# A change to a kernel

A Trainium2 kernel in raw Bass. Each change is traced through the code before it is run; then its result is given, and at the end why.

## The inputs

From the reference program:

~~~python
D_MODEL = 1024
BATCH = 1
SEQ = 256
DEPTH = 2
HEAD_DIM = 64
MOBA_HEADS = 8
MOBA_BLOCK = 256
MOBA_TOPK = 3
SB_HEADS = 8
MLA_HEADS = 8
MLA_Q_LORA = 256
MLA_KV_LORA = 128
MLA_NOPE = 64
MLA_ROPE = 32
MLA_V = 64
MLA_QK = MLA_NOPE + MLA_ROPE
ROPE_THETA = 500000.0
PARTIAL_ROT = HEAD_DIM // 4
Q_BLOCK = 128
D_FF = 2816
N_BRANCH = 3
BRANCH_W = 512
N_SUB = 3
EPS = 1e-6
MOBA_W = MOBA_HEADS * HEAD_DIM
SB_W = SB_HEADS * HEAD_DIM
SPLIT_1 = 3 * MOBA_W
SPLIT_2 = SPLIT_1 + 3 * SB_W
SPLIT_3 = SPLIT_2 + MLA_Q_LORA
SPLIT_4 = SPLIT_3 + MLA_KV_LORA
SPLIT_5 = SPLIT_4 + MLA_ROPE
N_IN = SPLIT_5 + N_BRANCH * D_MODEL
CHUNK = 64
N_MIXERS = 2
N_LAYERS_A = (DEPTH + 1) // 2
N_LAYERS_B = DEPTH // 2
A_HEADS = 8
A_HEAD_DIM = 64
A_V_DIM = 2 * A_HEAD_DIM
T5_BUCKETS = 32
T5_MAX_DIST = 1024
B_HEADS = 16
B_HEAD_DIM = D_MODEL // B_HEADS
LEFT_CHUNKS = 8
BAND = (LEFT_CHUNKS + 1) * CHUNK
MAX_REL = 256
N_EXPERTS = 16
N_GROUPS = 4
E_PER_GROUP = N_EXPERTS // N_GROUPS
TOPK_GROUPS = 1
def setup_inputs(seed=0):
    out = dict(first_inputs(seed))
    for name, value in second_inputs(seed + 1).items():
        if name != "x":
            out[name + "_2"] = value
    return out
def setup_inputs(seed=0):
    import zlib
    import numpy as np
    out = dict(_drawn_inputs(seed))
    spreads = {}
    factors = {'mla_q_norm': 3.23,
     'ada_b_2': 4.241,
     'norm_mix_g_2': 8.0,
     'norm_ffn_g_2': 3.979,
     't5_bias_2': 3.646,
     'a_q_gain_2': 8.0,
     'a_k_gain_2': 8.0,
     'a_lambda_2': 3.836,
     'a_subln_g_2': 8.0,
     'b_q_gain_2': 8.0,
     'b_k_gain_2': 8.0,
     'b_rel_bias_2': 8.0}
    for name, (base, spread) in spreads.items():
        noise = np.random.default_rng([zlib.crc32(name.encode()), seed]).standard_normal(out[name].shape)
        drawn = base * np.exp(spread * noise) if base else spread * noise
        out[name] = __import__('jax').numpy.asarray(drawn.astype(out[name].dtype))
    for name, factor in factors.items():
        out[name] = (out[name] * factor).astype(out[name].dtype)
    return out
~~~

## The kernel

This version passes the check below. Parts that the changes do not touch are left out, as marked.

~~~python
from contextlib import ExitStack
import math
import numpy as np
import concourse.bass as bass
from concourse import mybir
F32 = mybir.dt.float32
F32R = mybir.dt.float32r
ACT = mybir.ActivationFunctionType
ALU = mybir.AluOpType
AX = mybir.AxisListType.X
P = 128
S = 256
NT = S // P
D = 1024
KT = D // P
# ... lines 16 to 20 left out
QL, KVL, ROPE, NOPE = 256, 128, 32, 64
QK_C = NOPE + ROPE
ROT = HD // 4
THETA = 500000.0
EXP, EF = 16, 512
# ... lines 26 to 29 left out
BLK = 256
CW = 2048
STAGES = 6
PARTS = 3
NVEC = DEPTH * 9 + DEPTH * 6
N_ADA = NVEC * 4
NSUB = DEPTH * 3 + DEPTH * 2
FFN_BLOCKS = FF // BLK
MOE_BLOCKS = EXP * EF // BLK
# ... lines 39 to 58 left out
def make_plan():
# ... lines 60 to 78 left out
    at = dict.fromkeys(kinds, 0)
    at["n"] = N_ADA
    plan = []
    for step in steps:
        plan.append((step, dict(at)))
        kind = step[0]
        uses = {
# ... lines 86 to 94 left out
            "diff": dict(sc=16, mx=16, pr=16, u=8, ov=8), "route": dict(u=2, th=1),
        }
        if kind == "ffn":
            nb = step[2]
            used = dict(n=3 * nb, u=nb + 2, th=nb, tf=2, hid=nb)
            if step[3]:
                used.update(u=MOE_TURNS, th=MOE_HIGHS)
        elif kind == "soft":
            h = 16 if step[1] == "band" else 8
            used = dict(sc=h, mx=h, pr=h, u=h, ov=h)
        elif kind == "backT":
            used = dict(u=4, th=4, tf=4) if step[1] == "subln" else dict(u=4, th=4)
        else:
            used = uses[kind]
        for name, c in used.items():
# ... lines 110 to 125 stand in the diff
def build(nc, wstream, xin, const_in, vec_in, bgate_in, lam_in, rbias_in, t5_in, t5hot_in, rel_in, rw_in, out):
    plan = make_plan()
    n_chunks = plan[-1][1]["n"]
    assert n_chunks % STAGES == 0 and N_ADA % STAGES == 0 and N_ADA % PARTS == 0
    loc = {step: base for step, base in plan}
    with ExitStack() as ctx:
        def sb(name, shape, dt=F32):
            return ctx.enter_context(nc.sbuf_tensor(name, shape, dt))
        def sem(name):
            return ctx.enter_context(nc.semaphore(name))
        stage = sb("stage", [P, STAGES, CW])
        w_hi = sb("w_hi", [P, PARTS, CW], F32R)
        w_lo = sb("w_lo", [P, PARTS, CW], F32R)
        x = sb("x_tok", [P, NT, D])
        tok = sb("tok", [P, NT, D])
        hT_hi = sb("hT_hi", [P, KT, S], F32R)
        hT_lo = sb("hT_lo", [P, KT, S], F32R)
        proj_at = nc.sbuf_base
# ... lines 144 to 153 stand in the diff
        tf = sb("tf", [P, 2, 512])
        prob = tok[:, :, 512:896]
        probT = pair[:].rearrange("p a t c -> p a (t c)")[:, :, 0:384]
# ... lines 157 to 164 stand in the diff
        c_act = sb("c_act", [P, 2 * KT])
        c_tmp = sb("c_tmp", [P, 2 * KT])
        ss = sb("ss", [P, 64])
        rs = sb("rs", [P, 64])
        mhalf = sb("mhalf", [P, 64])
        nmax = sb("nmax", [P, 2, 2])
# ... lines 171 to 174 left out
        rw = sb("rw", [P, KT * EXP])
        rw_hi = sb("rw_hi", [P, KT * EXP], F32R)
        rw_lo = sb("rw_lo", [P, KT * EXP], F32R)
        rbias = sb("rbias", [P, EXP])
        gates = sb("gates", [P, NT, EXP])
        rank = sb("rank", [P, NT, EXP])
# ... lines 181 to 188 left out
        gu = ctx.enter_context(nc.psum_tensor("gu", [P, 2, 512], F32))
        tr = ctx.enter_context(nc.psum_tensor("tr", [P, 2, 512], F32))
        landed = [sem(f"landed{i}") for i in range(STAGES)]
        chunk_ready = sem("chunk_ready")
        hi_ready = sem("hi_ready")
        pe_used = sem("pe_used")
        tr_full = sem("tr_full")
        tr_free = sem("tr_free")
        th_ready = sem("th_ready")
        tf_ready = sem("tf_ready")
        sg_ready = sem("sg_ready")
        hid_ready = sem("hid_ready")
# ... lines 201 to 234 left out
        pick_ready = sem("pick_ready")
# ... lines 236 to 245 left out
        def cst(name):
            return const[:, CONST[name][0]:CONST[name][1]]
# ... lines 248 to 252 left out
        def _(sp):
# ... lines 254 to 257 left out
            with sp.Fori(1, n_chunks // STAGES) as i:
                for s in range(STAGES):
                    sp.wait_ge(chunk_ready, i * STAGES + (s + 1 - STAGES))
# ... lines 261 to 309 left out
        def _(act):
            ups = 0
            def hi(n, i=0, rounds=1):
                act.wait_ge(landed[n % STAGES], 16 * (n // STAGES + 1) + 16 * rounds * i)
                act.wait_ge(pe_used, n - N_ADA + 1 + STAGES * rounds * i)
                act.activation(w_hi[:, n % PARTS, :], stage[:, n % STAGES, :], ACT.Copy).then_inc(hi_ready, 1)
# ... lines 316 to 325 left out
            act.activation(c_tmp[:], vec[:, 0:2 * KT], ACT.Exp, scale=-1.0).then_inc(c_exp, 1)
            act.activation(rw_hi[:], rw[:], ACT.Copy).then_inc(rwhi_ready, 1)
            act.wait_ge(t5_mm, 1)
            act.activation(t5row, tr[0:8, 0, :], ACT.Copy).then_inc(t5_sb, 1)
# ... lines 330 to 338 left out
            def take_hi(b, rounds, dst, plain, width=512):
                for r in range(rounds):
                    if plain:
                        act.wait_ge(tr_full, b["u"] + r + 1)
# ... lines 343 to 348 left out
                    act.activation(d, src[:, 0:w], ACT.Copy).then_inc(th_ready, 1)
            def ffn(b, nb):
                peeled, turns = block_order(nb)
                n0, u0, g0 = b["n"], b["u"] + 0, b["hid"]
                def silu(g, i=0):
                    act.wait_ge(pe_used, n_b(g) - N_ADA + 1 + PARTS + STAGES * i)
                    if not isinstance(i, int) or g >= 1:
                        act.wait_ge(hid_ready, g0 + g + 2 * i)
                    act.activation(pair[:, 0], gu[:, :, 0:BLK], ACT.Silu).then_inc(sg_ready, 1)
                def n_b(g):
                    return n0 + 1 if g == 0 else n0 + 3 * g
                def turn_hi(g, u, i=0):
                    act.wait_ge(tr_full, u + 1 + 2 * i)
                    if not isinstance(i, int) or g >= 1:
                        act.wait_ge(pe_used, n0 + 3 * g + 1 - N_ADA + 1 + PARTS + STAGES * i)
                    act.activation(hid_hi, tr[:, u % 2, :], ACT.Copy).then_inc(th_ready, 1)
                def block_(g, i=0):
                    hi(n0 + 3 * g - 1, i)
                    silu(g - 1, i)
                    hi(n0 + 3 * g, i)
                    hi(n0 + 3 * g + 1, i)
                    turn_hi(g - 1, u_of(g - 1), i)
                def u_of(g):
                    return u0 + 2 + g
                for g in range(1, 1 + peeled):
                    block_(g)
                with act.Fori(0, turns) as i:
                    block_(1 + peeled, i)
                    block_(2 + peeled, i)
                silu(nb - 1)
                hi(n0 + 3 * nb - 1)
                turn_hi(nb - 1, u_of(nb - 1))
# ... lines 381 to 424 stand in the diff
                    act.wait_ge(m_ready, b["mx"] + a + 1)
                    s = (b["sc"] + a) % 2
                    for q, (lo, w) in enumerate(((0, 128), (128, 256))):
                        ins = act.activation(prob[:, s, lo:lo + w], prob[:, s, lo:lo + w], ACT.Exp,
                                             bias=nmax[:, s, q:q + 1], accum_out=rsum[:, s, q:q + 1])
                    ins.then_inc(p_ready, 1)
            ahead(N_ADA)
            for step, b in plan:
                kind = step[0]
                if kind == "norm":
                    k = step[1]
                    act.wait_ge(x_ready, k) if k else act.wait_ge(mod_ready, 1)
                    squares(b, [(x[:, t, :], D) for t in range(NT)])
                    take_hi(b, 4, hT_hi, False)
                elif kind == "ffn" and not step[3]:
                    ffn(b, step[2])
                elif kind == "ffn":
                    l = (step[1] - 3 * DEPTH) // 2
                    act.wait_ge(count_ready, l + 1)
                    most = act.value_load(fullest_i[0:1, 0:1], min_val=0, max_val=S)
                    with act.If(most <= P):
# ... lines 446 to 451 stand in the diff
                    for t in range(NT):
                        ins = act.activation(tok[:, 1, :], acc[:, 2 * t:2 * t + 2, :].rearrange("p a c -> p (a c)"),
                                             ACT.Square, scale=D ** -0.5, accum_out=ss[:, t:t + 1])
                        if t < NT - 1:
                            own(ins)
                    ins.then_inc(rs_req, 1)
                elif kind == "proj":
                    blocks = step[1]
                    def evac(j):
                        act.wait_ge(pe_used, b["n"] + 2 * j + 2 - N_ADA + PARTS)
                        w = 512 if j < 6 else PROJ_W - 6 * 512
                        act.activation(proj[:, :, 512 * j:512 * j + w], acc[:, 2 * (j % 2):2 * (j % 2) + 2, 0:w],
                                       ACT.Copy).then_inc(ev_ready, 1)
                    for j in range(blocks):
                        if j:
                            hi(b["n"] + 2 * j)
# ... lines 468 to 501 left out
                elif kind == "mla_up":
                    n = b["n"]
                    q_out = acc[:].rearrange("p (t a) c -> p t (a c)", t=NT)
                    act.wait_ge(pe_used, n + 1 - N_ADA + PARTS)
                    act.activation(proj[:, :, MQ:MQ + NH * QK_C], q_out[:, :, 0:NH * QK_C], ACT.Copy).then_inc(ev_ready, 1)
                    act.wait_ge(pe_used, n + 2 - N_ADA + PARTS)
# ... lines 508 to 516 left out
                elif kind == "merge":
# ... lines 518 to 524 left out
                    act.wait_ge(tr_free, b["u"] + 2)
# ... lines 526 to 533 left out
                    for j in range(6):
# ... lines 535 to 540 left out
                        if j % 2 == 0:
                            for r in range(2):
                                u = b["u"] + j + r
                                act.wait_ge(tr_full, u + 1)
                                d = yT_hi[:, 2 * r:2 * r + 2, :].rearrange("p a s -> p (a s)")
                                act.activation(d, tr[:, u % 2, :], ACT.Copy).then_inc(th_ready, 1)
# ... lines 547 to 561 left out
                elif kind == "out_norm":
                    act.wait_ge(o_free, b["ov"])
                    act.activation(tok[:], proj[:, :, 0:D], ACT.Square, scale=128 ** -0.5).then_inc(sq_ready, 1)
                elif kind == "route":
                    act.wait_ge(tr_full, b["u"] + 1)
                    act.activation(rt[:, 0, :], tr[:, b["u"] % 2, 0:NT * EXP], ACT.Exp, scale=-1.0).then_inc(th_ready, 1)
        @block.vector
        def _(dve):
            ups = 0
            turn, per_turn = 0, 0
            def own(ins):
# ... lines 573 to 575 left out
                dve.wait_ge(dve_up, ups + per_turn * turn)
            def lo(n, i=0, rounds=1):
                dve.wait_ge(hi_ready, n - N_ADA + 1 + STAGES * rounds * i)
                dve.tensor_tensor(w_lo[:, n % PARTS, :], stage[:, n % STAGES, :], w_hi[:, n % PARTS, :].bitcast(F32),
                                  ALU.subtract).then_inc(chunk_ready, 1)
# ... lines 581 to 586 left out
            def take_lo(b, rounds, dst_hi, dst_lo, cols=None, width=(512, 512, 512, 512)):
                def rest(r):
                    dve.wait_ge(th_ready, b["th"] + r + 1)
                    w = width[r]
                    src = tf[:, (b["tf"] + r) % 2, 0:w] if cols else tr[:, (b["u"] + r) % 2, 0:w]
                    dve.tensor_tensor(flat(dst_lo[:, 2 * r:2 * r + w // S, :]), src,
                                      flat(dst_hi[:, 2 * r:2 * r + w // S, :]).bitcast(F32),
                                      ALU.subtract).then_inc(tr_free, 1)
                for r in range(rounds):
                    if cols:
                        dve.wait_ge(tr_full, b["u"] + r + 1)
# ... lines 598 to 608 left out
            def gate_row(b, k, u, between=None):
                dve.wait_ge(tr_free, u + 2)
# ... lines 611 to 615 left out
                for r in range(2):
                    dve.wait_ge(tr_full, u + r + 1)
                    dve.tensor_copy(tok[:, 0, r * 512:(r + 1) * 512], tr[:, (u + r) % 2, :]).then_inc(tr_free, 1)
            dve.nop().then_inc(tr_free, 2)
            dve.nop().then_inc(ada_out, 1)
# ... lines 621 to 635 left out
            for lo_turn, hi_turn, c0 in ((0, first_turns, 0), (first_turns, NVEC // 6, KT)):
                with dve.Fori(lo_turn, hi_turn) as i:
                    base = ups
                    turn, per_turn = i - lo_turn, 24
                    for q in range(6):
                        dve.wait_ge(ada_sum, 6 * i + q + 1)
                        for kp in range(4):
# ... lines 643 to 645 left out
                            for j in range(2):
# ... lines 647 to 655 left out
                                else:
                                    ins.then_inc(chunk_ready, 1)
                                    dve.wait_ge(chunk_ready, 24 * i + n + 1)
# ... lines 659 to 664 left out
                turn, per_turn = 0, 0
# ... lines 666 to 676 left out
            def ffn(b, k, nb, moe):
                peeled, turns = block_order(nb)
                n0, g0, th0, u0 = b["n"], b["hid"], b["th"], b["u"] + 2
                sg, hid = pair[:, 0], pair[:, 1]
                def silu(g, i=0, expert=None):
                    dve.wait_ge(sg_ready, g0 + g + 1 + 2 * i)
# ... lines 683 to 690 left out
                    ins.then_inc(hid_ready, 1)
                def turn_lo(g, i=0):
                    dve.wait_ge(th_ready, th0 + g + 1 + 2 * i)
                    dve.tensor_tensor(hid_lo, tr[:, (u0 + g) % 2, :], hid_hi.bitcast(F32),
                                      ALU.subtract).then_inc(tr_free, 1)
                def block_(g, i=0):
                    lo(n0 + 3 * g - 1, i)
                    silu(g - 1, i)
                    lo(n0 + 3 * g, i)
                    lo(n0 + 3 * g + 1, i)
# ... lines 701 to 703 left out
                    block_(g)
                with dve.Fori(0, turns) as i:
                    block_(1 + peeled, i)
                    block_(2 + peeled, i)
                silu(nb - 1)
                lo(n0 + 3 * nb - 1)
# ... lines 710 to 761 stand in the diff
                    u = b["u"] + 2 + r
                    dve.wait_ge(tr_full, u + 1)
# ... lines 764 to 775 stand in the diff
                ahead(n0 + 3 * MOE_BLOCKS)
            def soft_max_in(b, a, mask, scale):
                s = a % 2
                dve.wait_ge(s_full, b["sc"] + a + 1)
                dve.scalar_tensor_tensor(prob[:, s, :], gu[:, s, 0:384], scale, cst(mask),
# ... lines 781 to 784 left out
            def turn_prob(b, h):
                dve.wait_ge(tr_full, b["u"] + h + 1)
                if h >= 2:
                    dve.wait_ge(o_full, b["ov"] + h - 1)
                dve.tensor_copy(probT[:, h % 2, :], tr[:, (b["u"] + h) % 2, 0:384]).then_inc(tr_free, 1)
# ... lines 790 to 800 left out
            for step, b in plan:
                kind = step[0]
                if kind == "norm":
# ... lines 804 to 808 left out
                    take_lo(b, 4, hT_hi, hT_lo,
# ... lines 810 to 812 left out
                elif kind == "ffn":
                    l = (step[1] - 3 * DEPTH) // 2
                    dve.wait_ge(count_ready, l + 1)
                    most = dve.value_load(fullest_i[0:1, 0:1], min_val=0, max_val=S)
                    with dve.If(most <= P):
# ... lines 818 to 825 stand in the diff
                    if k < 6:
                        dve.wait_ge(rs_done, b["req"] + 1)
                    else:
                        dve.wait_ge(pe_used, b["n"] - N_ADA + PARTS)
                    for t in range(NT):
# ... lines 831 to 843 left out
                elif kind == "rope_p":
                    dve.wait_ge(ev_ready, b["ev"])
                    half = ROT // 2
# ... lines 847 to 853 left out
                    dve.nop().then_inc(src_ready, 1)
                elif kind == "rope_m":
                    dve.wait_ge(ev_ready, b["ev"])
                    half = ROPE // 2
# ... lines 858 to 867 left out
                    dve.nop().then_inc(src_ready, 1)
                elif kind == "qkT":
                    rounds = 4 if step[1] == "pairs" else 8
                    rows = QK_C if step[1] == "mla" else P
                    for r in range(rounds):
                        u = b["u"] + r
                        dve.wait_ge(tr_full, u + 1)
                        dst, src = flat(qk[0:rows, 2 * r:2 * r + 2, :]), tr[0:rows, u % 2, :]
                        if step[1] != "wide":
                            dve.tensor_copy(dst, src).then_inc(tr_free, 1)
                        elif r < 4:
                            dve.tensor_scalar(dst, src, col(step[4] + "_q", 0), HD ** -0.5,
                                              ALU.mult, ALU.mult).then_inc(tr_free, 1)
                        else:
                            dve.tensor_scalar(dst, src, col(step[4] + "_k", 0), None, ALU.mult).then_inc(tr_free, 1)
# ... lines 883 to 980 left out
                elif kind == "merge":
                    l = step[1]
                    flat4 = pair[:].rearrange("p a t c -> p a (t c)")
                    def finish(j):
                        n = b["n"] + 3 * j
                        dve.wait_ge(e_ready, b["mg"] + j + 1)
                        dve.wait_ge(pe_used, n + 3 - N_ADA + PARTS)
                        half = tok[:, :, 512 * (j % 2):512 * (j % 2) + 512]
                        br = acc[:, 2 * (j % 2):2 * (j % 2) + 2, :]
                        if j < 2:
                            dve.tensor_tensor(half, flat4, br, ALU.mult).then_inc(mg_ready, 1)
                        else:
                            own(dve.tensor_tensor(flat4, flat4, br, ALU.mult))
                            dve.tensor_tensor(half, half, flat4, ALU.add).then_inc(mg_ready, 1)
                    for j in range(6):
# ... lines 996 to 1001 left out
                        if j % 2 == 0:
                            for r in range(2):
                                dve.wait_ge(th_ready, b["th"] + j + r + 1)
                                dve.tensor_tensor(flat(yT_lo[:, 2 * r:2 * r + 2, :]), tr[:, (b["u"] + j + r) % 2, :],
                                                  flat(yT_hi[:, 2 * r:2 * r + 2, :]).bitcast(F32),
                                                  ALU.subtract).then_inc(tr_free, 1)
                        dve.wait_ge(pe_used, n + 2 - N_ADA + PARTS)
# ... lines 1009 to 1012 left out
                        dve.tensor_tensor(flat4, gu[:], bias, ALU.add).then_inc(z_ready, 1)
# ... lines 1014 to 1047 left out
                elif kind == "route":
# ... lines 1049 to 1056 left out
                    dve.wait_ge(th_ready, b["th"] + 1)
                    dve.tensor_scalar(sc, sc, 1.0, None, ALU.add).then_inc(tr_free, 1)
                    dve.wait_ge(tr_free, b["u"] + 1 + 2)
# ... lines 1060 to 1069 left out
                    last = small[:, 8:16].unsqueeze(2)
# ... lines 1071 to 1091 left out
                    dve.nop().then_inc(sent_ready, 1)
# ... lines 1093 to 1097 left out
                    dve.wait_ge(tr_full, u + 1)
# ... lines 1099 to 1101 left out
                    dve.tensor_scalar(rank_f, rank_f, -1.0, None, ALU.add).then_inc(tr_free, 1)
                    dve.tensor_copy(fullest_i[:], fullest[:]).then_inc(count_ready, 1)
        @block.tensor
        def _(pe):
            def mm3(dst, l_hi, l_lo, r_hi, r_lo, start, stop):
                pe.matmul(dst, l_hi, r_hi, start=start, stop=False, skip_group_check=True)
                pe.matmul(dst, l_hi, r_lo, start=False, stop=False, skip_group_check=True)
                return pe.matmul(dst, l_lo, r_hi, start=False, stop=stop, skip_group_check=True)
            def chunk_wait(n, i=0, rounds=1):
                pe.wait_ge(chunk_ready, n + 1 + STAGES * rounds * i)
            def columns(n, dst, k0, kts, first, last, width=512, src=(hT_hi, hT_lo), i=0, pitch=512):
                chunk_wait(n, i)
# ... lines 1114 to 1119 left out
                ins.then_inc(pe_used, 1)
            def rows(n, lhs, first, last, i=0, rounds=1):
                chunk_wait(n, i, rounds)
                s = n % PARTS
                for k in range(2):
                    for t in range(NT):
                        l_hi, l_lo = lhs(k, t)
                        for h in range(2):
                            c = slice(k * D + h * 512, k * D + (h + 1) * 512)
                            ins = mm3(acc[:, 2 * t + h, :], l_hi, l_lo, w_hi[:, s, c], w_lo[:, s, c],
                                      first and k == 0, last and k == 1)
                ins.then_inc(pe_used, 1)
            def turn(u, srcs, i=0, per=0):
                pe.wait_ge(tr_free, u + 1 + per * i)
                for j, src in enumerate(srcs):
                    rows_ = src.shape[-1]
                    ins = pe.transpose(tr[0:rows_, u % 2, j * P:(j + 1) * P], src, ident)
                ins.then_inc(tr_full, 1)
            def gate_row(b, u):
                for r in range(2):
                    pe.wait_ge(tf_ready, b["tf"] + r + 1)
                    pe.wait_ge(tr_free, u + r + 1)
                    pe.matmul(tr[:, (u + r) % 2, :], ones, tf[:, (b["tf"] + r) % 2, :], start=True,
                              stop=True).then_inc(tr_full, 1)
            def ffn(b, nb):
                peeled, turns = block_order(nb)
                n0, u0, g0 = b["n"], b["u"] + 2, b["hid"]
                def up(n, half, g, i=0):
                    if half == 0:
                        pe.wait_ge(hid_ready, g0 + g + 2 * i)
                    columns(n, lambda t: gu[:, t, :], 4 * half, 4, half == 0, half == 1, i=i)
                def turn_hidden(g, i=0):
                    hid = pair[:, 1]
                    pe.wait_ge(hid_ready, g0 + g + 1 + 2 * i)
                    turn(u0 + g, [hid[:, t, k * P:(k + 1) * P] for k in range(2) for t in range(NT)], i, 2)
                def down(n, g, first=False, last=False, i=0):
                    pe.wait_ge(tr_free, u0 + g + 1 + 2 + 2 * i)
                    rows(n, lambda k, t: tuple(v[:, (2 * k + t) * P:(2 * k + t + 1) * P] for v in (hid_hi, hid_lo)),
                         first, last, i)
                def block_(g, i=0):
                    up(n0 + 3 * g - 1, 0, g, i)
                    turn_hidden(g - 1, i)
                    up(n0 + 3 * g, 1, g, i)
                    down(n0 + 3 * g + 1, g - 1, isinstance(i, int) and g == 1, False, i)
                pe.wait_ge(tr_free, b["u"] + 2)
                up(n0, 0, 0)
                up(n0 + 1, 1, 0)
                gate_row(b, b["u"])
                for g in range(1, 1 + peeled):
                    block_(g)
                with pe.Fori(0, turns) as i:
                    block_(1 + peeled, i)
                    block_(2 + peeled, i)
                turn_hidden(nb - 1)
# ... lines 1174 to 1243 stand in the diff
                if h >= 2:
                    pe.wait_ge(o_free, b["ov"] + h - 1)
                o = acc[:, h % 2, :]
                small_mm(o[:, 0:width], pT[:, 0:128], v(0))
                small_mm(o[:, P:P + width], pT[:, 128:256], v(0), True, False)
                small_mm(o[:, P:P + width], pT[:, 256:384], v(1), False, True).then_inc(o_full, 1)
            pe.nop().then_inc(pe_used, PARTS)
            pe.nop().then_inc(ada_sum, 2)
            pe.wait_ge(ld, 16 * 8)
            pe.matmul(tr[0:8, 0, :], t5[:], t5hot, start=True, stop=True).then_inc(t5_mm, 1)
            with pe.Fori(0, NVEC // 6) as i:
                for q in range(6):
                    pe.wait_ge(chunk_ready, 24 * i + 4 * q + 4)
                    if q == 0:
                        pe.wait_ge(ada_out, i + 1)
                    for j in range(KT):
# ... lines 1260 to 1263 left out
            for step, b in plan:
                kind = step[0]
                if kind == "norm":
                    pe.wait_ge(src_ready, b["src"] + 1)
                    for r in range(4):
                        turn(b["u"] + r, [tok[:, t, (2 * r + k) * P:(2 * r + k + 1) * P] for k in range(2) for t in range(NT)])
                elif kind == "ffn" and not step[3]:
                    ffn(b, step[2])
                elif kind == "ffn":
                    l = (step[1] - 3 * DEPTH) // 2
                    pe.wait_ge(count_ready, l + 1)
                    most = pe.value_load(fullest_i[0:1, 0:1], min_val=0, max_val=S)
                    with pe.If(most <= P):
# ... lines 1277 to 1282 stand in the diff
                    for j in range(step[1]):
                        if j >= 2:
                            pe.wait_ge(ev_ready, b["ev"] + j - 1)
                        w = 512 if j < 6 else PROJ_W - 6 * 512
                        for half in range(2):
                            columns(b["n"] + 2 * j + half, lambda t: acc[:, 2 * (j % 2) + t, 0:w], 4 * half, 4,
                                    half == 0, half == 1, w)
                elif kind == "qkT":
# ... lines 1291 to 1296 left out
                    for r in range(nq):
                        turn(b["u"] + r, [proj[:, t, c:c + w] for c in cols[2 * r:2 * r + 2] for t in range(NT)])
                elif kind in ("soft", "diff", "stick"):
# ... lines 1300 to 1307 left out
                    def scores(a):
# ... lines 1309 to 1311 left out
                        if a == 0:
                            pe.wait_ge(tr_free, b["u"] + 2)
# ... lines 1314 to 1325 left out
                    def scores_T(a):
                        q, k = head(a)
                        s = gu[:, a % 2, :]
                        if a == 0:
                            pe.wait_ge(tr_free, b["u"] + 2)
# ... lines 1331 to 1333 left out
                        small_mm(s[:, 256:384], k[:, P:S], q[:, P:S]).then_inc(s_full, 1)
# ... lines 1335 to 1358 left out
                    else:
# ... lines 1360 to 1362 left out
                        def finish(h):
# ... lines 1364 to 1371 left out
                            pe.wait_ge(tr_free, b["u"] + h + 1 + 2)
# ... lines 1373 to 1392 left out
                elif kind == "mla_up":
                    n = b["n"]
                    pe.wait_ge(tr_free, b["u"] + 2)
                    pe.wait_ge(o_free, b["ov"])
                    wide = acc[:].rearrange("p (t a) c -> p t a c", t=NT)
                    chunk_wait(n)
# ... lines 1399 to 1405 left out
                    ins.then_inc(pe_used, 1)
                    chunk_wait(n + 1)
# ... lines 1408 to 1414 left out
                    ins.then_inc(pe_used, 1)
                elif kind == "merge":
                    pe.wait_ge(o_free, b["ov"])
                    for j in range(6):
# ... lines 1419 to 1429 left out
                        pe.wait_ge(tr_free, b["u"] + 2 * (j // 2 + 1) + 2)
# ... lines 1431 to 1438 left out
                elif kind == "out":
                    pe.wait_ge(tr_free, b["u"] + 2)
# ... lines 1441 to 1445 left out
                elif kind == "route":
                    pe.wait_ge(rw_ready, 1)
                    pe.wait_ge(tr_free, b["u"] + 2)
# ... lines 1449 to 1453 left out
                    ins.then_inc(tr_full, 1)
                    l = step[1]
                    pe.wait_ge(sent_ready, l + 1)
                    pe.wait_ge(tr_free, b["u"] + 2)
# ... lines 1458 to 1463 left out
                    ins.then_inc(tr_full, 1)
# ... lines 1465 to 1474 left out
    put("slots", np.tile(r, (P, 1)))
# ... lines 1476 to 1486 left out
    put("rank", np.tile(np.arange(EXP, 0, -1), (P, NT)))
# ... lines 1488 to 1493 left out
def weight_stream(a):
    n_chunks = make_plan()[-1][1]["n"]
    w = np.zeros((n_chunks, P, CW), np.float32)
    at = 0
# ... lines 1498 to 1524 left out
        for half in range(2):
# ... lines 1526 to 1587 left out
~~~

## The check

Each version is built for the chip and then run in the instruction-level simulator with its race detector on. The run must end, and the outputs must be finite and agree with the reference within bounds. A version can fail by a data race, a semaphore race, a deadlock, NaN or inf, wrong values, a read of memory that it has not written, or a refusal by the build. The simulator fills memory that was never written with NaN and refuses most reads of bytes that still belong to an earlier tile.

## Change 1, to the kernel above

~~~diff
--- before.py
+++ after.py
@@ -110,16 +110,21 @@
             at[name] += c
     plan.append((("end",), dict(at)))
     return plan
-MOE_TURNS = 2 + 8 + 5 * EXP + MOE_BLOCKS
-MOE_HIGHS = 4 * EXP + MOE_BLOCKS
-def moe_gather_at(u0, e):
-    return u0 if e == 0 else u0 + 6 + 7 * (e - 1)
-def moe_scatter_at(u0, g):
-    if g == 0:
-        return u0 + 5
-    if g >= MOE_BLOCKS - 3:
-        return u0 + 11 + 7 * (EXP - 2) + g - (MOE_BLOCKS - 3)
-    return u0 + 11 + 7 * ((g + 1) // 2 - 1) + (g + 1) % 2
+PAIRS = EXP // 2
+MOE_TURNS = 2 + 8 + 9 * PAIRS + MOE_BLOCKS
+MOE_HIGHS = 8 * PAIRS + MOE_BLOCKS
+def moe_order(start, per_pair):
+    first = start + per_pair - 4
+    def gather(p, r):
+        return start + r if p == 0 else first - 1 + per_pair * (p - 1) + 1 + 3 * (r // 2) + (r % 2 if r < 8 else 0)
+    def scatter(g):
+        p, j = (g + 1) // 4, (g + 1) % 4
+        if g >= MOE_BLOCKS - 5:
+            p, j, step = PAIRS - 1, g + 5 - MOE_BLOCKS, 1
+        else:
+            step = 3
+        return first - 1 + per_pair * p + step * j
+    return gather, scatter
 def block_order(nb):
     peeled = 1 if nb % 2 == 0 else 2
     return peeled, (nb - 1 - peeled) // 2
@@ -144,10 +149,13 @@
         proj = sb("proj", [P, NT, PROJ_W])
         h_hi = nc.alloc_sbuf_tensor_at("h_hi", [P, NT, D], F32R, offset=proj_at)
         h_lo = nc.alloc_sbuf_tensor_at("h_lo", [P, NT, D], F32R, offset=proj_at + NT * D * 4)
-        pick = nc.alloc_sbuf_tensor_at("pick", [P, 2, NT, P], F32R, offset=proj_at + 2 * NT * D * 4)
+        pick = nc.alloc_sbuf_tensor_at("pick", [P, NT, 2 * P], F32R, offset=proj_at + 2 * NT * D * 4)
+        g_lo = nc.alloc_sbuf_tensor_at("g_lo", [P, KT, S], F32R, offset=proj_at + 2 * NT * (D + P) * 4)
         yT_hi = sb("yT_hi", [P, 4, S], F32R)
         yT_lo = sb("yT_lo", [P, 4, S], F32R)
+        qk_at = nc.sbuf_base
         qk = sb("qk", [P, 16, S])
+        g_hi = nc.alloc_sbuf_tensor_at("g_hi", [P, KT, S], F32R, offset=qk_at)
         pair = sb("pair", [P, 2, NT, BLK])
         hid_hi = yT_hi[:, 0:2, :].rearrange("p a s -> p (a s)")
         hid_lo = yT_lo[:, 0:2, :].rearrange("p a s -> p (a s)")
@@ -157,8 +165,9 @@
         mixp = tf[:, 0, 0:384]
         bias_in = proj[:, :, 3072:3456]
         rope_t = pair[:, 0].rearrange("p t c -> p (t c)").rearrange("p (i w) -> p i w", i=4)
-        pickg = qk[:, 0:2, :].rearrange("p a (t s) -> p a t s", t=NT)
-        pickT = qk[:, 2:4, :]
+        pickT = qk[:, 8:12, :].rearrange("p (b e) s -> p b (e s)", b=2)
+        pickg = qk[:, 12:14, :]
+        gathered = ((hT_hi, hT_lo), (g_hi, g_lo))
         const = sb("const", [P, N_CONST])
         vec = sb("vec", [P, N_VEC])
         mod = sb("mod", [P, NVEC, KT])
@@ -381,44 +390,46 @@
                 ahead(n0 + 3 * nb)
             def moe(b, l):
                 n0, g0 = b["n"], b["hid"]
-                u0, th_u = b["u"] + 2 + 8, None
+                gather_u, scatter_u = moe_order(b["u"] + 2 + 8, 13)
                 def chunk_of(g):
                     return n0 if g == 0 else n0 + 3 * g - 1
                 def silu(g, i=0):
-                    act.wait_ge(pe_used, chunk_of(g) + 1 - N_ADA + 1 + PARTS + 12 * i)
+                    act.wait_ge(pe_used, chunk_of(g) + 1 - N_ADA + 1 + PARTS + 24 * i)
                     if not isinstance(i, int) or g >= 2:
-                        act.wait_ge(hid_ready, g0 + g - 1 + 4 * i)
+                        act.wait_ge(hid_ready, g0 + g - 1 + 8 * i)
                     act.activation(pair[:, 0, g % 2, :], gu[:, g % 2, 0:BLK], ACT.Silu).then_inc(sg_ready, 1)
-                def turn_hi(g, u, i=0):
-                    act.wait_ge(tr_full, u + 1 + 14 * i)
+                def turn_hi(g, i=0):
+                    u = scatter_u(g)
+                    act.wait_ge(tr_full, u + 1 + 26 * i)
                     if not isinstance(i, int) or g >= 1:
-                        act.wait_ge(pe_used, n0 + 3 * g + 1 - N_ADA + 1 + PARTS + 12 * i)
+                        act.wait_ge(pe_used, n0 + 3 * g + 1 - N_ADA + 1 + PARTS + 24 * i)
                     act.activation(hid_hi, tr[:, u % 2, :], ACT.Copy).then_inc(th_ready, 1)
-                def gather_hi(e, u, i=0):
-                    for r in range(4):
-                        act.wait_ge(tr_full, u + r + 1 + 14 * i)
-                        dst = hT_hi[:, 2 * r:2 * r + 2, (e % 2) * P:(e % 2 + 1) * P]
-                        act.activation(dst, tr[:, (u + r) % 2, 0:2 * P].rearrange("p (k s) -> p k s", k=2),
-                                       ACT.Copy).then_inc(th_ready, 1)
-                def expert(e, i=0):
-                    for g in (2 * e, 2 * e + 1):
+                def gather_hi(p, r, i=0):
+                    u = gather_u(p, r)
+                    act.wait_ge(tr_full, u + 1 + 26 * i)
+                    act.activation(gathered[p % 2][0][:, r, :], tr[:, u % 2, 0:S], ACT.Copy).then_inc(th_ready, 1)
+                def pair_of(p, i=0):
+                    for j in range(4):
+                        g = 4 * p + j
                         if g:
-                            hi(chunk_of(g), i, 2)
+                            hi(chunk_of(g), i, 4)
                             silu(g - 1, i)
-                            hi(chunk_of(g) + 1, i, 2)
-                            hi(chunk_of(g) + 2, i, 2)
-                            turn_hi(g - 1, moe_scatter_at(u0, g - 1), i)
-                    if not (isinstance(i, int) and e == EXP - 1):
-                        gather_hi(e + 1, moe_gather_at(u0, e + 1), i)
-                gather_hi(0, u0)
-                expert(0)
-                with act.Fori(0, (EXP - 2) // 2) as i:
-                    expert(1, i)
-                    expert(2, i)
-                expert(EXP - 1)
+                            hi(chunk_of(g) + 1, i, 4)
+                            hi(chunk_of(g) + 2, i, 4)
+                            turn_hi(g - 1, i)
+                        if p < PAIRS - 1:
+                            for r in (2 * j, 2 * j + 1):
+                                gather_hi(p + 1, r, i)
+                for r in range(KT):
+                    gather_hi(0, r)
+                pair_of(0)
+                with act.Fori(0, (PAIRS - 2) // 2) as i:
+                    pair_of(1, i)
+                    pair_of(2, i)
+                pair_of(PAIRS - 1)
                 silu(MOE_BLOCKS - 1)
                 hi(n0 + 3 * MOE_BLOCKS - 1)
-                turn_hi(MOE_BLOCKS - 1, moe_scatter_at(u0, MOE_BLOCKS - 1))
+                turn_hi(MOE_BLOCKS - 1)
                 ahead(n0 + 3 * MOE_BLOCKS)
             def soft(b, heads):
                 for a in range(heads):
@@ -446,6 +457,7 @@
                         moe(b, l)
                     with act.Else():
                         ffn(b, step[2])
+                        act.wait_ge(th_ready, b["th"] + MOE_BLOCKS)
                         act.nop().then_inc(th_ready, MOE_HIGHS - MOE_BLOCKS)
                 elif kind == "resid" and step[1] < 6:
                     act.wait_ge(pe_used, b["n"] - N_ADA + PARTS)
@@ -710,52 +722,49 @@
                 turn_lo(nb - 1)
                 ahead(n0 + 3 * nb)
             def moe(b, k, l):
-                n0, g0, th0 = b["n"], b["hid"], b["th"]
-                u0 = b["u"] + 2 + 8
-                def select(e, i=0):
-                    at = slice(e, e + 1) if isinstance(i, int) else bass.ds(2 * i + e, 1)
-                    for t in range(NT):
-                        dve.tensor_scalar(pick[:, e % 2, t, :], cst("slots"), rank[:, t, at], None, ALU.is_equal)
-                        ins = dve.tensor_scalar(pickg[:, e % 2, t, :], cst("slots"), rank[:, t, at], gates[:, t, at],
-                                                ALU.is_equal, ALU.mult)
+                n0, g0 = b["n"], b["hid"]
+                gather_u, scatter_u = moe_order(b["u"] + 2 + 8, 13)
+                gather_th, scatter_th = moe_order(b["th"], 12)
+                def select(p, i=0):
+                    for e in range(2):
+                        at = slice(2 * p + e, 2 * p + e + 1) if isinstance(i, int) else bass.ds(4 * i + 2 * p + e, 1)
+                        for t in range(NT):
+                            dst = slice(e * P, (e + 1) * P)
+                            dve.tensor_scalar(pick[:, t, dst], cst("slots"), rank[:, t, at], None, ALU.is_equal)
+                            ins = dve.tensor_scalar(pickg[:, t, dst], cst("slots"), rank[:, t, at], gates[:, t, at],
+                                                    ALU.is_equal, ALU.mult)
                     ins.then_inc(pick_ready, 1)
-                def th_at(g=None, e=None):
-                    if e is not None:
-                        return th0 if e == 0 else th0 + 4 + 1 + 6 * (e - 1)
-                    if g == 0:
-                        return th0 + 4
-                    if g >= MOE_BLOCKS - 3:
-                        return th0 + 9 + 6 * (EXP - 2) + g - (MOE_BLOCKS - 3)
-                    return th0 + 9 + 6 * ((g + 1) // 2 - 1) + (g + 1) % 2
-                def gather_lo(e, i=0):
-                    u = moe_gather_at(u0, e)
-                    for r in range(4):
-                        dve.wait_ge(th_ready, th_at(e=e) + r + 1 + 12 * i)
-                        dst = hT_lo[:, 2 * r:2 * r + 2, (e % 2) * P:(e % 2 + 1) * P]
-                        dve.tensor_copy(dst, tr[:, (u + r) % 2, 2 * P:4 * P].rearrange("p (k s) -> p k s", k=2)
-                                        ).then_inc(tr_free, 1)
-                    dve.wait_ge(tr_full, u + 5 + 14 * i)
-                    dve.tensor_copy(pickT[:, e % 2, :], tr[:, (u + 4) % 2, 0:S]).then_inc(tr_free, 1)
+                def gather_lo(p, r, i=0):
+                    u = gather_u(p, r)
+                    if r < KT:
+                        dve.wait_ge(th_ready, gather_th(p, r) + 1 + 24 * i)
+                        dve.tensor_copy(gathered[p % 2][1][:, r, :], tr[:, u % 2, S:2 * S]).then_inc(tr_free, 1)
+                    else:
+                        dve.wait_ge(tr_full, u + 1 + 26 * i)
+                        dve.tensor_copy(pickT[:, p % 2, :], tr[:, u % 2, :]).then_inc(tr_free, 1)
                 def hidden(g, i=0):
-                    dve.wait_ge(sg_ready, g0 + g + 1 + 4 * i)
+                    dve.wait_ge(sg_ready, g0 + g + 1 + 8 * i)
                     dve.tensor_tensor(pair[:, 1, g % 2, :], pair[:, 0, g % 2, :], gu[:, g % 2, BLK:2 * BLK],
                                       ALU.mult).then_inc(hid_ready, 1)
                 def turn_lo(g, i=0):
-                    dve.wait_ge(th_ready, th_at(g=g) + 1 + 12 * i)
-                    dve.tensor_tensor(hid_lo, tr[:, moe_scatter_at(u0, g) % 2, :], hid_hi.bitcast(F32),
+                    dve.wait_ge(th_ready, scatter_th(g) + 1 + 24 * i)
+                    dve.tensor_tensor(hid_lo, tr[:, scatter_u(g) % 2, :], hid_hi.bitcast(F32),
                                       ALU.subtract).then_inc(tr_free, 1)
-                def expert(e, i=0):
-                    for g in (2 * e, 2 * e + 1):
+                def pair_of(p, i=0):
+                    for j in range(4):
+                        g = 4 * p + j
                         if g:
-                            lo(n0 + 3 * g - 1, i, 2)
+                            lo(n0 + 3 * g - 1, i, 4)
                             hidden(g - 1, i)
-                            lo(n0 + 3 * g, i, 2)
-                            if g % 2 and not (isinstance(i, int) and e == EXP - 1):
-                                select(e + 1, i)
-                            lo(n0 + 3 * g + 1, i, 2)
+                            lo(n0 + 3 * g, i, 4)
+                        if j == 0 and p < PAIRS - 1:
+                            select(p + 1, i)
+                        if g:
+                            lo(n0 + 3 * g + 1, i, 4)
                             turn_lo(g - 1, i)
-                    if not (isinstance(i, int) and e == EXP - 1):
-                        gather_lo(e + 1, i)
+                        if p < PAIRS - 1:
+                            for r in (2 * j, 2 * j + 1) + ((8,) if j == 3 else ()):
+                                gather_lo(p + 1, r, i)
                 gate_row(b, k, b["u"])
                 for r in range(8):
                     part, t, half = r // 4, r // 2 % 2, r % 2
@@ -764,12 +773,13 @@
                     dve.tensor_copy((h_hi, h_lo)[part][:, t, half * 512:(half + 1) * 512],
                                     tr[:, u % 2, :]).then_inc(tr_free, 1)
                 select(0)
-                gather_lo(0)
-                expert(0)
-                with dve.Fori(0, (EXP - 2) // 2) as i:
-                    expert(1, i)
-                    expert(2, i)
-                expert(EXP - 1)
+                for r in range(KT + 1):
+                    gather_lo(0, r)
+                pair_of(0)
+                with dve.Fori(0, (PAIRS - 2) // 2) as i:
+                    pair_of(1, i)
+                    pair_of(2, i)
+                pair_of(PAIRS - 1)
                 hidden(MOE_BLOCKS - 1)
                 lo(n0 + 3 * MOE_BLOCKS - 1)
                 turn_lo(MOE_BLOCKS - 1)
@@ -818,8 +828,9 @@
                         moe(b, step[1], l)
                     with dve.Else():
                         ffn(b, step[1], step[2], True)
+                        dve.wait_ge(tr_free, b["u"] + 2 + 2 + MOE_BLOCKS)
                         dve.nop().then_inc(tr_free, MOE_TURNS - MOE_BLOCKS - 2)
-                        dve.nop().then_inc(pick_ready, EXP)
+                        dve.nop().then_inc(pick_ready, PAIRS)
                 elif kind == "resid":
                     k = step[1]
                     dve.wait_ge(tr_free, b["u"] + 2)
@@ -1174,70 +1185,75 @@
                 down(n0 + 3 * nb - 1, nb - 1, False, True)
             def moe(b, l):
                 n0, g0 = b["n"], b["hid"]
-                u0 = b["u"] + 2 + 8
-                def gather(e, i=0):
-                    u = moe_gather_at(u0, e)
-                    pe.wait_ge(pick_ready, l * EXP + e + 1 + 2 * i)
-                    for r in range(4):
-                        pe.wait_ge(tr_free, u + r + 1 + 14 * i)
-                        for part, h in enumerate((h_hi, h_lo)):
-                            for k in range(2):
-                                dst = tr[:, (u + r) % 2, (2 * part + k) * P:(2 * part + k + 1) * P]
-                                for t in range(NT):
-                                    ins = pe.matmul(dst, h[:, t, (2 * r + k) * P:(2 * r + k + 1) * P], pick[:, e % 2, t, :],
-                                                    start=(t == 0), stop=(t == NT - 1), skip_group_check=True)
-                        ins.then_inc(tr_full, 1)
-                    turn(u + 4, [pickg[:, e % 2, t, :] for t in range(NT)], i, 14)
+                gather_u, scatter_u = moe_order(b["u"] + 2 + 8, 13)
+                def gather(p, r, i=0):
+                    u = gather_u(p, r)
+                    if r == KT:
+                        turn(u, [pickg[:, t, e * P:(e + 1) * P] for e in range(2) for t in range(NT)], i, 26)
+                        return
+                    if r == 0:
+                        pe.wait_ge(pick_ready, l * PAIRS + p + 1 + 2 * i)
+                    pe.wait_ge(tr_free, u + 1 + 26 * i)
+                    for part, h in enumerate((h_hi, h_lo)):
+                        for t in range(NT):
+                            ins = pe.matmul(tr[:, u % 2, part * S:(part + 1) * S], h[:, t, r * P:(r + 1) * P],
+                                            pick[:, t, :], start=(t == 0), stop=(t == NT - 1), skip_group_check=True)
+                    ins.then_inc(tr_full, 1)
                 def up(g, half, i=0):
-                    e, n = g // 2, (n0 if g == 0 else n0 + 3 * g - 1) + half
+                    p, n = g // 4, (n0 if g == 0 else n0 + 3 * g - 1) + half
                     if half == 0:
-                        pe.wait_ge(tr_free, moe_gather_at(u0, e) + 4 + 1 + 2 + 14 * i)
+                        if g % 4 == 0:
+                            pe.wait_ge(tr_free, gather_u(p, KT) + 1 + 2 + 26 * i)
                         if not isinstance(i, int) or g >= 2:
-                            pe.wait_ge(hid_ready, g0 + g - 1 + 4 * i)
-                    pe.wait_ge(chunk_ready, n + 1 + 12 * i)
-                    slots = slice((e % 2) * P, (e % 2 + 1) * P)
+                            pe.wait_ge(hid_ready, g0 + g - 1 + 8 * i)
+                    chunk_wait(n, i, 4)
+                    slots = slice((g // 2 % 2) * P, (g // 2 % 2 + 1) * P)
+                    src_hi, src_lo = gathered[p % 2]
                     for k in range(4):
                         c = slice(k * 512, (k + 1) * 512)
-                        ins = mm3(gu[:, g % 2, :], hT_hi[:, 4 * half + k, slots], hT_lo[:, 4 * half + k, slots],
+                        ins = mm3(gu[:, g % 2, :], src_hi[:, 4 * half + k, slots], src_lo[:, 4 * half + k, slots],
                                   w_hi[:, n % PARTS, c], w_lo[:, n % PARTS, c], half == 0 and k == 0, half == 1 and k == 3)
                     ins.then_inc(pe_used, 1)
                 def scatter(g, i=0):
-                    u = moe_scatter_at(u0, g)
-                    pe.wait_ge(hid_ready, g0 + g + 1 + 4 * i)
-                    pe.wait_ge(tr_free, u + 1 + 14 * i)
+                    u = scatter_u(g)
+                    pe.wait_ge(hid_ready, g0 + g + 1 + 8 * i)
+                    pe.wait_ge(tr_free, u + 1 + 26 * i)
+                    e = g // 2 % 2
                     for k in range(2):
                         ins = pe.matmul(tr[:, u % 2, k * S:(k + 1) * S], pair[:, 1, g % 2, k * P:(k + 1) * P],
-                                        pickT[:, (g // 2) % 2, :], start=True, stop=True)
+                                        pickT[:, (g // 4) % 2, e * S:(e + 1) * S], start=True, stop=True)
                     ins.then_inc(tr_full, 1)
-                def expert(e, i=0):
-                    for g in (2 * e, 2 * e + 1):
+                def down(g, first=False, last=False, i=0):
+                    pe.wait_ge(tr_free, scatter_u(g) + 1 + 2 + 26 * i)
+                    n = n0 + 3 * g + (4 if g < MOE_BLOCKS - 1 else 2)
+                    rows(n, lambda k, t: tuple(v[:, (2 * k + t) * P:(2 * k + t + 1) * P] for v in (hid_hi, hid_lo)),
+                         first, last, i, 4)
+                def pair_of(p, i=0):
+                    for j in range(4):
+                        g = 4 * p + j
                         up(g, 0, i)
                         if g:
                             scatter(g - 1, i)
                         up(g, 1, i)
-                        if g % 2 and not (isinstance(i, int) and e == EXP - 1):
-                            gather(e + 1, i)
+                        if p < PAIRS - 1:
+                            for r in (2 * j, 2 * j + 1) + ((KT,) if j == 3 else ()):
+                                gather(p + 1, r, i)
                         if g:
-                            down_after(g - 1, i)
-                def down_after(g, i):
-                    pe.wait_ge(tr_free, moe_scatter_at(u0, g) + 1 + 2 + 14 * i)
-                    rows(n0 + 3 * g + 4, lambda k, t: tuple(v[:, (2 * k + t) * P:(2 * k + t + 1) * P] for v in (hid_hi, hid_lo)),
-                         isinstance(i, int) and g == 0, False, i, 2)
+                            down(g - 1, g == 1, False, i)
                 gate_row(b, b["u"])
                 for r in range(8):
                     part, t, half = r // 4, r // 2 % 2, r % 2
                     src = (hT_hi, hT_lo)[part]
                     turn(b["u"] + 2 + r, [src[:, 4 * half + k, t * P:(t + 1) * P].bitcast(F32) for k in range(4)])
-                gather(0)
-                expert(0)
-                with pe.Fori(0, (EXP - 2) // 2) as i:
-                    expert(1, i)
-                    expert(2, i)
-                expert(EXP - 1)
+                for r in range(KT + 1):
+                    gather(0, r)
+                pair_of(0)
+                with pe.Fori(0, (PAIRS - 2) // 2) as i:
+                    pair_of(1, i)
+                    pair_of(2, i)
+                pair_of(PAIRS - 1)
                 scatter(MOE_BLOCKS - 1)
-                pe.wait_ge(tr_free, moe_scatter_at(u0, MOE_BLOCKS - 1) + 1 + 2)
-                rows(n0 + 3 * MOE_BLOCKS - 1,
-                     lambda k, t: tuple(v[:, (2 * k + t) * P:(2 * k + t + 1) * P] for v in (hid_hi, hid_lo)), False, True)
+                down(MOE_BLOCKS - 1, False, True)
             def small_mm(dst, lhs, rhs, start=True, stop=True):
                 return pe.matmul(dst, lhs, rhs, start=start, stop=stop, skip_group_check=True)
             def value_mm(b, h, pT, v, width):
@@ -1277,6 +1293,7 @@
                         moe(b, l)
                     with pe.Else():
                         ffn(b, step[2])
+                        pe.wait_ge(tr_full, b["u"] + 2 + MOE_BLOCKS)
                         pe.nop().then_inc(tr_full, MOE_TURNS - MOE_BLOCKS - 2)
                 elif kind == "proj":
                     pe.wait_ge(tr_free, b["u"] + 2)
~~~

### Trace

1. The hunks, in order.
- Constants: `PAIRS` = 8, `MOE_BLOCKS` = 16·512/256 = 32, `MOE_TURNS` = 114, `MOE_HIGHS` = 96; `moe_order` numbers the gather and scatter turns.
- SBUF: `pick` becomes [P, NT, 256]; new `g_lo` lies over `proj`, new `g_hi` over `qk`.
- Views: `pickT` = `qk[:, 8:12]`, `pickg` = `qk[:, 12:14]`, `gathered` alternates hT and g.
- ACT `moe`: pairs; strides 24 (`pe_used`), 8 (`hid_ready`), 26 (`tr_full`); `rounds` = 4.
- ACT `Else`: new wait on `th_ready`.
- DVE `moe`: `select` per pair, `gather_lo(p, r)`, `th_ready` stride 24.
- DVE prologue and loop: nine gathers, `Fori(0, 3)`.
- DVE `Else`: new wait on `tr_free`; `pick_ready` += 8.
- PE `moe`: `gather(p, r)`, `up`, `scatter`, `down`.
- PE `Else`: new wait on `tr_full`.

2. Do the aliases overlap? `h_hi` and `h_lo` take bytes 0–16383 of `proj`. `pick` is 2·256·4 = 2048 B, at 16384–18431. `g_lo` starts at 2·2·1152·4 = 18432 and ends at 26624. `bias_in = proj[:, :, 3072:3456]` makes `proj` at least 2·3456·4 = 27648 B, so `g_lo` fits. `g_hi` is 8192 B, rows 0–7 of `qk`; `pickT` and `pickg` start at row 8. No new space is allocated and the ranges are disjoint.

3. Operands and first writers. `g_hi` is written by ACT `gather_hi(1, r)` from PSUM, `g_lo` by DVE `gather_lo(1, r)`, both before `up(4, ·)` in program order. The gather matmul writes 256 fp32 columns, inside one bank. The `part` = 1 group starts after the `part` = 0 group has had both matmuls. The Trainium skill, "PSUM — Partial Sum Buffer", states that a first matmul clears written-bits and leaves data, so part 0 survives. DVE reads the bank after `th_ready` from ACT's copy, so the two engines never share it at once.

4. The turn protocol. `tr_free` starts at 2, so it reads v + 3 once turn v is freed. `tr_full` reads v + 1 once turn v is written. Both counts hold only if the number given to a turn equals its place in PE's issue order. Let s = `b["u"]` + 10, so `first` = s + 9.

5. PE's issue order against the formulas.
- Prologue: `gather(0, r)`, r = 0..8, places s..s+8; the formula gives `start + r`. Equal.
- j = 0: `gather(1, 0)`, `gather(1, 1)` at s+9, s+10; the formula `first + 3*(r//2) + r%2` gives s+9, s+10.
- j = 1: `scatter(0)` at s+11, formula `first - 1 + 3` = s+11; r = 2, 3 at s+12, s+13. Equal.
- j = 2: `scatter(1)` s+14; r = 4, 5 at s+15, s+16. Equal.
- j = 3: `scatter(2)` s+17; r = 6, 7 at s+18, s+19; r = 8 has place s+20.
- The formula for r = 8: `3 * (r // 2)` = 12, and `(r % 2 if r < 8 else 0)` = 0, giving s+9+12 = s+21.
- `scatter(3)`: p = 1, j = 0, `first - 1 + 13` = s+21, its true place.

So `gather_u(1, 8)` is one above its place and equals `scatter_u(3)`. No turn is numbered s+20.

6. What does PE do with u = s+21? `turn` runs `pe.wait_ge(tr_free, u + 1 + per * i)`, which asks for s+22, the release of turn s+19 by `gather_lo(1, 7)`. DVE reaches that line through `lo(n0+10)` and `turn_lo(2)`. `hi(n0+10)` needs chunk n0+7 used, which is `down(1)`, already issued. The wait is therefore met. The transposes go to bank (s+21) % 2, the bank just freed by r = 7, behind both its ACT and DVE reads, so no race arises. The increment brings `tr_full` to s+21.

7. DVE next runs `gather_lo(1, 8)`: `dve.wait_ge(tr_full, u + 1 + 26 * i)` asks for s+22. One more PE turn is needed, and the next one in PE's stream is `scatter(3)`. `tr_free` stands at s+22 while DVE is held here.

8. Can PE reach `scatter(3)`? `down(2)` waits for `scatter_u(2) + 3` = s+20 and for chunk n0+10; both are met. The loop then opens with `pair_of(1, 0)` and `up(4, 0)`. Since `g % 4 == 0`, it runs `pe.wait_ge(tr_free, gather_u(p, KT) + 1 + 2 + 26 * i)` = s+24. In the printed `moe` bodies only DVE raises `tr_free`, and DVE is stopped at step 7 with the count at s+22. `scatter(3)` comes after this wait. PE waits for DVE and DVE waits for PE.

9. ACT cannot break the cycle. It raises neither `tr_full` nor `tr_free` in `moe`. It runs `hi(n0+11)`, `silu(3)` and at most `hi(n0+13)`, then `turn_hi(3)` waits for `tr_full` ≥ s+22 and stops as well.

10. Is anything met before the hang?
- `th_ready` with `per_pair` = 12: `first` = th+8; gathers 0, 1 at th+8, th+9, `scatter(0)` th+10, `scatter(2)` th+16, r = 7 th+18, `scatter(3)` th+19. These match ACT's order, and r = 8 is never asked of it.
- Single-buffered `pick` and `pickg`: `select(1)` follows `gather_lo(0, 8)`, which waited for `tr_full` ≥ s+9. The Trainium skill, "TensorE: Matmul & The Clock Gate", states that matmuls finish in program order, so all pair-0 reads of `pick` are done.
- `gather_hi(0, r)` overwrites `hT_hi` after `tr_full` ≥ s+r+1, later than the transposes that read it.
- Chunks: `up(0)` n0, n0+1; `up(1)` n0+2, n0+3; `down(0)` n0+4. `turn_hi(g)` waits on chunk n0+3g+1, which is `down(g-1)`, the last reader of `hid_hi`.

Pair 0 runs clean up to its final gather.

11. Later trips and totals. Eight blocks per trip give 24 chunks, 26 turns and 24 highs, matching the strides. The tail `scatter(27..31)` is s+99..s+103, so 104 turns = 72 + 32, agreeing with `MOE_TURNS` − 10. The r = 8 offset would recur for every p ≥ 1.

12. The `Else` arms. `ffn` ends with `th_ready` = th+32, `tr_full` = u+2+32 and `tr_free` = u+2+2+32. The three new waits ask for exactly these values and can be met. `pick_ready` += 8 matches `l * PAIRS`.

13. Which arm runs? `If(most <= P)` picks `moe` when no expert holds more than 128 of the 256 tokens. The routing lines that form `fullest` are left out. With 16 experts a load above half the sequence needs strong skew, and it would have to occur in both MoE layers for `moe` to be skipped.

14. Weighing. One fault was found: the number s+21 for a turn at place s+20. It gives a wait cycle between `up(4, 0)` and `gather_lo(1, 8)` on every schedule that enters `moe`, and steps 6 and 10 found no race ahead of it. A pass needs both layers to take `Else`, whose new waits close in step 12. The forecast is a hang at the end of the first pair in the first layer that takes the `moe` arm.

Verdict before the run: it deadlocks (chance of passing: 6 in 100).

### Result

The version deadlocked.

~~~text
DeadlockException: Deadlock detected!
simulate(): machine quiescent with 10 timeline(s) still parked — deadlock:
  Core 0: DVE waits for PE, PE waits for DVE.
  The program has branches, so an instruction said to be still to come may never run.
  Core 0: DVE is stuck at I-5609 (TensorCopy, kernel.py:744): tr_full (Sem109) is 231 and must be >= 232. PE I-13151 (Matmult, kernel.py:1223) would add 1, but comes 17 instructions after I-17045, where PE is stuck; 146 more instructions would add to it.
  Core 0: PE is stuck at I-17045 (FusedRegOps, just before kernel.py:1118): tr_free (Sem110) is 232 and must be >= 234. DVE I-5609 (TensorCopy, kernel.py:744) would add 1, but DVE is stuck at it; 147 more instructions would add to it.
  Core 0: SP is stuck at I-16948 (FusedRegOps, just before kernel.py:264): chunk_ready (Sem106) is 355 and must be >= 356. DVE I-5620 (TensorTensor, kernel.py:591) would add 1, but comes 4 instructions after I-5609, where DVE is stuck; 122 more instructions would add to it.
  Core 0: PL is stuck at I-241 (TensorScalarPtr, kernel.py:293): rs_req (Sem115) is 18 and must be >= 19. ACT I-2171 (Activation, kernel.py:343) would add 1, 
~~~

## Trying a fix

Step 5 found it, and steps 7 and 8 close the cycle: gather_u(1, 8) = 231 at true place 230. DVE's tr_full wait asks 232 at 231, PE's tr_free wait asks 234 at 232. The r = 8 offset must be 11, not 12; SP and PL merely follow.

~~~diff
--- before.py
+++ after.py
@@ -117,5 +117,5 @@
     first = start + per_pair - 4
     def gather(p, r):
-        return start + r if p == 0 else first - 1 + per_pair * (p - 1) + 1 + 3 * (r // 2) + (r % 2 if r < 8 else 0)
+        return start + r if p == 0 else first + per_pair * (p - 1) + 3 * (r // 2) + (r % 2 if r < 8 else -1)
     def scatter(g):
         p, j = (g + 1) // 4, (g + 1) % 4
~~~

For r = 8 the formula now gives offset 11, between r = 7 at 10 and the next scatter at 12, for every p ≥ 1. PE, DVE and up's tr_free wait all use it; r below 8, the th_ready numbers and the 114-turn total stay. No space changes. The risk is a race in later pairs or in the Else arms that the hang hid; the recounted buffer reuse shows none. Chance of passing: 86 in 100.

The patched version passed the check.

The patched version passed, so with r = 8 at its place the wait cycle is gone; it was not run on a chip. The patch cures the fault: it changes one number, adds no wait, and keeps the whole change with its pairing and overlap. The same function serves PE, DVE and `up`, so no second place needs mending; `gather_th` is never asked for r = 8. The pass does not show that the `Else` arms ran.

## Why change 1 failed

The deciding rule comes from the code: `tr_full` and `tr_free` count turns, so a turn's number must equal its place in PE's issue order. Before the change, `gather` gave its transpose turn the number `u + 4`, directly after the four turns `u + r`, and the next scatter followed at `u + 5`. The closed form lost that adjacency at its special-cased last index.

The cycle lies in the emitted semaphore waits, so a chip taking the `moe` arm would hang too (not run).

The trace in hindsight. Steps 5, 7 and 8 decided it and hold. Step 13 rested on left-out routing lines and a guess about expert load; DVE stuck at a `TensorCopy` behind `tr_full`, with PE's `scatter` matmul named as the next increment, settles that the `moe` arm was entered. Step 9's stop of ACT at `turn_hi(3)` is likely, but the printed message ends before naming where ACT stands. The trace named no second fault, and the patched version showed none.

To carry over. When a change rewrites a closed-form formula that numbers turns on counting semaphores, list the producer's issue order for one full period and compare each formula value with its place, above all the special-cased last index. A number set above its place, as here, makes a wait depend on a turn not yet issued.
